# A change to a kernel

A Trainium2 kernel in raw Bass. Each change is traced through the code before it is run; then its result is given, and at the end why.

## The inputs

From the reference program:

~~~python
D_MODEL = 1024
BATCH = 1
SEQ = 256
DEPTH = 2
HEAD_DIM = 64
N_HEADS_SB = 8
N_HEADS_RET = 8
N_HEADS_SWA = 16
N_KV_SWA = 4
WINDOW = 128
Q_BLOCK = 128
RET_CHUNK = 128
ROPE_THETA = 10000.0
N_GROUPS = 4
EXPERTS_PER_GROUP = 8
N_EXPERTS = N_GROUPS * EXPERTS_PER_GROUP
TOP_K_IN_GROUP = 2
D_EXPERT = 512
MOE_BLOCK = 256
EPS = 1e-6
W_SB = N_HEADS_SB * HEAD_DIM
W_RET = N_HEADS_RET * HEAD_DIM
IN_AB = 3 * W_SB + 4 * W_RET
OUT_AB = W_SB + W_RET
W_Q_SWA = N_HEADS_SWA * HEAD_DIM
W_KV_SWA = N_KV_SWA * HEAD_DIM
IN_C = W_Q_SWA + 2 * W_KV_SWA
N_EVEN = (DEPTH + 1) // 2
N_ODD = DEPTH // 2
kernel_name = 'hybrid_sb_retnet_swa_hmoe'
_drawn_inputs = setup_inputs
def setup_inputs(seed: int = 0) -> dict:
    key = jax.random.key(seed)
    ks = jax.random.split(key, 20)
    f32 = jnp.float32
    nrm = lambda k, shape, fan_in: jax.random.normal(k, shape, f32) * (fan_in ** -0.5)
    return {
        'x': jax.random.normal(ks[0], (BATCH, SEQ, D_MODEL), f32),
        'attn_norm_g': 1.0 + 0.02 * jax.random.normal(ks[1], (DEPTH, D_MODEL), f32),
        'ffn_norm_g': 1.0 + 0.02 * jax.random.normal(ks[2], (DEPTH, D_MODEL), f32),
        'w_in_ab': nrm(ks[3], (N_EVEN, D_MODEL, IN_AB), D_MODEL),
        'w_out_ab': nrm(ks[4], (N_EVEN, OUT_AB, D_MODEL), OUT_AB),
        'ret_gn_g': 1.0 + 0.02 * jax.random.normal(ks[5], (N_EVEN, W_RET), f32),
        'w_in_c': nrm(ks[6], (N_ODD, D_MODEL, IN_C), D_MODEL),
        'b_in_c': 0.02 * jax.random.normal(ks[7], (N_ODD, IN_C), f32),
        'sinks': 0.5 * jax.random.normal(ks[8], (N_ODD, N_HEADS_SWA), f32),
        'w_out_c': nrm(ks[9], (N_ODD, W_Q_SWA, D_MODEL), W_Q_SWA),
        'b_out_c': 0.02 * jax.random.normal(ks[10], (N_ODD, D_MODEL), f32),
        'w_group': nrm(ks[11], (DEPTH, D_MODEL, N_GROUPS), D_MODEL),
        'w_expert_router': nrm(ks[12], (DEPTH, D_MODEL, N_EXPERTS), D_MODEL),
        'w_gate': nrm(ks[13], (DEPTH, N_EXPERTS, D_MODEL, D_EXPERT), D_MODEL),
        'w_up': nrm(ks[14], (DEPTH, N_EXPERTS, D_MODEL, D_EXPERT), D_MODEL),
        'w_down': nrm(ks[15], (DEPTH, N_EXPERTS, D_EXPERT, D_MODEL), D_EXPERT),
        'final_norm_g': 1.0 + 0.02 * jax.random.normal(ks[16], (D_MODEL,), f32),
    }
def setup_inputs(seed=0):
    import zlib
    import numpy as np
    out = dict(_drawn_inputs(seed))
    spreads = {}
    factors = {'sinks': 4.896, 'final_norm_g': 2.864}
    for name, (base, spread) in spreads.items():
        noise = np.random.default_rng([zlib.crc32(name.encode()), seed]).standard_normal(out[name].shape)
        drawn = base * np.exp(spread * noise) if base else spread * noise
        out[name] = __import__('jax').numpy.asarray(drawn.astype(out[name].dtype))
    for name, factor in factors.items():
        out[name] = (out[name] * factor).astype(out[name].dtype)
    return out
~~~

## The kernel

This version passes the check below. Parts that the changes do not touch are left out, as marked.

~~~python
from contextlib import ExitStack
import numpy as np
import concourse.bass as bass
from concourse import mybir
F32 = mybir.dt.float32
I32 = mybir.dt.int32
ALU = mybir.AluOpType
ACT = mybir.ActivationFunctionType
AX_X = mybir.AxisListType.X
P = 128
D = 1024
S = 256
NB = S // P
KD = D // P
HD = 64
HALF = 512
DEPTH = 2
SB_HEADS = 8
SB_GROUPS = SB_HEADS // 2
RET_HEADS = 8
# ... lines 21 to 28 left out
EXPERTS = 32
GROUPS = 4
PER_GROUP = EXPERTS // GROUPS
DE = 512
MH = DE // P
CAP = 32
QUAD = P // CAP
PASSES = S // CAP
QUADS = EXPERTS // QUAD
QUAD_UNITS = 3 * QUAD
ROUTER = GROUPS + EXPERTS
RING = 7
# ... lines 41 to 45 left out
LOGIT_PITCH = 64
# ... lines 47 to 50 left out
NORMS = 2 * DEPTH + 1
EARLY = {"ident": 128, "before": 128, "neg_from": 128, "cos": NB * HD, "sin": NB * HD}
LATE = {"router": DEPTH * KD * ROUTER, "gn_gain": 4, "swa_mask": TRI, "slots": CAP, "first4": GROUPS,
        "first8": PER_GROUP, "out_bias": KD}
def by_chunk(rows):
# ... lines 56 to 61 stand in the diff
    f32 = np.float32
    p, c = np.arange(P)[:, None], np.arange(P)[None, :]
    before = (p < c).astype(f32)
    inv = f32(10000.0) ** (-np.arange(0, HD, 2, dtype=f32) / f32(HD))
# ... lines 66 to 69 left out
    gains = by_chunk(np.concatenate([np.stack([attn_norm_g, ffn_norm_g], 1).reshape(2 * DEPTH, D), final_norm_g[None]]))
# ... lines 71 to 83 left out
def hybrid_trunk(nc, b_in_c, sinks, w_gate, w_up, w_down, xT, w_ab, w_c, wo_ab, wo_c, gain_table, early_table,
                 late_table, decay_table, out):
    ctx = ExitStack()
    with ctx:
# ... lines 88 to 90 left out
        def sem(name):
            return ctx.enter_context(nc.semaphore(name))
        ring = sb("ring", [P, RING, UNIT])
        hT = sb("hT", [P, KD, S])
        hg = sb("hg", [P, KD, S])
        hr = sb("hr", [P, NB, KD, P])
        sq_sum = sb("sq_sum", [P, S])
        gains = sb("gains", [P, NORMS, KD])
        early = sb("early", [P, sum(EARLY.values())])
        late = sb("late", [P, sum(LATE.values())])
        ones = sb("ones", [P, P])
# ... lines 102 to 112 left out
        def flat(v):
            return v.rearrange("p a b -> p (a b)")
        pos = [0]
        def carve(*shape, at=None):
            n = int(np.prod(shape))
            lo = pos[0] if at is None else at
            if at is None:
                pos[0] += n
            assert lo + n <= ARENA
            v = arena[:, lo:lo + n]
            if len(shape) == 2:
                v = v.rearrange("p (a b) -> p a b", a=shape[0])
            if len(shape) == 3:
                v = v.rearrange("p (a b c) -> p a b c", a=shape[0], b=shape[1])
            return v
# ... lines 128 to 161 left out
        pos[0] = spare(3)
        c_q, attT = carve(NB, D), carve(KD, S)
# ... lines 164 to 175 stand in the diff
        def small(*shape):
            n = int(np.prod(shape))
# ... lines 178 to 199 left out
        ident, before, neg_from = spot["ident"], spot["before"], spot["neg_from"]
# ... lines 201 to 205 left out
        bank = [ctx.enter_context(nc.psum_tensor(f"bank{i}", [P, HALF], F32)) for i in range(8)]
        gains_in, early_in, late_in = sem("gains_in"), sem("early_in"), sem("late_in")
        x_in = [sem(f"x_in{j}") for j in range(3)]
        first_in = [sem(f"first_unit_in{j}") for j in range(2)]
        decay_in = sem("decay_in")
        rows_in = sem("bias_rows_in")
        ones_set = sem("ones_set")
        dve_step, act_step, pool_step = sem("dve_step"), sem("act_step"), sem("pool_step")
        h_done = sem("h_done")
# ... lines 215 to 220 stand in the diff
        diag_done = sem("diag_done")
        spread_done = sem("spread_done")
        over_rms_done = sem("over_rms_done")
        hr_turned = sem("hr_turned")
# ... lines 225 to 230 stand in the diff
            "gn", "gn_var", "gn_root", "gn_turned", "gn_cat", "out")}
        w_landed = [sem(f"mixer_weights_landed{i}") for i in range(RING)]
        cc = {n: sem("c_" + n) for n in (
            "used", "biased", "rope_swap", "roped", "k_turned", "k", "q_turned", "q", "scores", "masked",
            "prob", "sink", "sink_exp", "inverse", "p_scaled", "p_turned", "pT_even", "pT_odd", "o", "att", "out")}
        parked = [sem(f"parked{i}") for i in range(PARKED)]
        once = {n: sem("routing_" + n) for n in (
            "logits", "gates", "group_less", "group_exp", "second", "second_exp",
            "chosen", "ranked", "fullest", "fullest_row", "rounds")}
        moe = []
# ... lines 241 to 244 left out
            m["landed"] = [sem(f"m{l}_landed{i}") for i in range(LOOP)]
            moe.append(m)
        out_v = out.rearrange("(p k) n -> p k n", k=KD)
# ... lines 248 to 251 left out
        FREE_BANKS = [[2, 3], [0, 1]]
        Y_BANKS = [0, 1, 2, 3]
        C_IN_BANKS = [[6, 7], [2, 3], [6, 7]]
        C_TURN_BANK, C_VALUE_BANK = 0, 1
        RANKS, FULLEST, SUMS = 2 * LOGIT_PITCH, 256, 448
# ... lines 257 to 262 left out
        def slot_in(s):
            return as_in(home(s))
        def slot_out(s):
            return as_out(home(s))
        LOOP_SLOTS = [[2, 3, 4, 5, RING + 3, 6, 0, 1], [4, 5, 6, 0, RING + 3, 1, 2, 3]]
        PARK_SLOTS = [RING, RING + 1, RING + 2]
        FIRST_RING = QUAD_UNITS - PARKED
        def c_slot(u):
            return (6, 0, 1, 2, 3)[u]
        def ring_place(i, j):
            if i == 0:
                v, turns = (j if j < LOOP else j - PARKED), 0
            else:
                which, t = i
                v, turns = FIRST_RING + which * QUAD_UNITS + j, 3 * t
            return v % LOOP, v // LOOP + 1 + turns
# ... lines 279 to 292 left out
        def of_block(t, b):
            return t[:, b * P:(b + 1) * P]
        def quad_rows(t):
            return t.rearrange("p b (s c) -> p b s c", s=QUAD)
        def of_quad(t, i):
            return spread(t[:, :, bass.ds(QUAD * i, QUAD)], CAP)
# ... lines 299 to 306 stand in the diff
            off = (head % 2) * HD
            return t[off:off + HD, head // 2 if chunk is None else chunk, :]
        block = ctx.enter_context(nc.Block())
        @block.sync
        def _(sp):
            def expert_unit(l, e, kind):
                one = bass.ds(e, 1)
                if kind < 2:
                    return (w_gate, w_up)[kind][l, one].rearrange("a (p k) n -> p (a k) n", k=KD)
                return w_down[l, one].rearrange("a (p m) n -> p (a m) n", m=MH)
# ... lines 317 to 320 left out
            def load(l, e, j, k):
                sp.dma_start(view(j, LOOP_SLOTS[l][k]),
                             expert_unit(l, e, j // QUAD)).then_inc(moe[l]["landed"][k], 16)
            def first(l, j):
# ... lines 325 to 327 left out
            def experts(l):
# ... lines 329 to 331 left out
                for k, (e, j) in enumerate(opening):
                    sp.dma_start(home(LOOP_SLOTS[l][k])[:, 0:LOW], expert_flat(l, e, j // QUAD)[:, 0:LOW]).then_inc(m["low_landed"], 16)
                sp.wait_ge(m["used"], 1)
                for k, (e, j) in enumerate(opening):
                    sp.dma_start(home(LOOP_SLOTS[l][k])[:, LOW:UNIT],
                                 expert_flat(l, e, j // QUAD)[:, LOW:UNIT]).then_inc(m["landed"][k], 16)
                for j in range(QUAD - 1, QUAD_UNITS):
                    if j in (3, 7, 8):
                        sp.wait_ge(m["used"], {3: 2, 7: 3, 8: 4}[j])
                    load(l, QUAD + j % QUAD, j, ring_place((0, 0), j)[0])
# ... lines 342 to 354 stand in the diff
                return last
            for j, ks in enumerate(FIRST_CHUNKS):
                sp.dma_start(hT[:, ks, :], xT[:, ks, :]).then_inc(x_in[j], 16)
                sp.dma_start(slot_in(0)[:, ks, :], w_ab[0][:, ks, :]).then_inc((*first_in, w_landed[0])[j], 16)
            for u in range(1, AB_UNITS):
                s = u % RING
                if u >= RING:
                    sp.wait_ge(ab["used"], u - RING + 1)
# ... lines 363 to 382 left out
            last = experts(0)
            for u in range(C_UNITS):
                if u in (0, C_UNITS - 1):
                    sp.wait_ge(moe[0]["used"], 3 * last + (2 if u == 0 else 3))
                if u == 1:
                    for dst, src, n in ((sinks_b[:], sinks, SWA_HEADS), (c_bin, b_in_c, C_IN * HALF)):
                        sp.dma_start(dst, row_bcast(src, n)).then_inc(rows_in, 16)
                if u < C_IN:
                    sp.dma_start(slot_in(c_slot(u)), w_c[u]).then_inc(w_landed[AB_UNITS - RING + u], 16)
                else:
                    sp.dma_start(slot_out(c_slot(u)), wo_c_v[u - C_IN]).then_inc(w_landed[AB_UNITS - RING + u], 16)
            first(1, 0)
            sp.wait_ge(moe[0]["used"], 3 * last + 4)
            first(1, 1)
            for j, u in ((2, 0), (3, 1), (5, 2)):
                sp.wait_ge(cc["used"], u + 1)
                first(1, j)
            sp.wait_ge(cc["roped"], C_IN)
            park(1, 0)
            sp.wait_ge(cc["used"], C_UNITS - 1)
# ... lines 403 to 407 left out
            sp.wait_ge(cc["out"], KD)
            first(1, 7)
# ... lines 410 to 417 stand in the diff
            steps = [0]
            def link(op):
                steps[0] += 1
                op.then_inc(pool_step, 1)
                pool.wait_ge(pool_step, steps[0])
            link(pool.memset(minus_half[:], -0.5))
            pool.memset(ones[:], 1.0).then_inc(ones_set, 1)
            pool.memset(neg_ones[:], -1.0).then_inc(ones_set, 1)
            def inverse_rms(n):
                pool.wait_ge(ms_out, n + 1)
# ... lines 428 to 434 stand in the diff
                op.then_inc(summed, 1)
            inverse_rms(0)
            for v, dst in enumerate((r_q, r_k)):
                pool.wait_ge(ab["rope_mul"], v + 1)
                pool.tensor_tensor(flat(dst), flat(rope_a), flat(rope_b), ALU.add).then_inc(ab["roped"], 1)
# ... lines 440 to 479 left out
                normalise(pair)
            sum_squares(3)
# ... lines 482 to 487 stand in the diff
            def link(op):
                steps[0] += 1
                op.then_inc(act_step, 1)
                act.wait_ge(act_step, steps[0])
            act.dma_start(gains[:].rearrange("p n k -> p (n k)"), gain_table).then_inc(gains_in, 16)
            def scale_chunk(n, k):
                act.activation(hg[:, k, :], hT[:, k, :], ACT.Copy, scale=gains[:, n, k:k + 1]).then_inc(scaled, 1)
# ... lines 495 to 501 stand in the diff
                    if k == ks.start:
                        act.wait_ge(x_in[j], 16)
                scale_chunk(0, k)
# ... lines 505 to 511 left out
            def tokens_out(l):
# ... lines 513 to 517 left out
                for high in range(2):
                    for b in range(NB):
                        act.wait_ge(hr_turned, 4 * l + 2 * high + b + 1)
                        op = act.activation(flat(hr[:, b, 4 * high:4 * high + 4, :]), hr_bank(l, b, high)[:], ACT.Copy,
                                            scale=rstd[:, n, b:b + 1])
# ... lines 523 to 561 left out
            def experts(l):
# ... lines 563 to 576 left out
                def silu(i, first=False):
                    act.wait_ge(m["used"], 3 * i + 1)
# ... lines 579 to 581 left out
                def copy_hidden(i):
                    act.wait_ge(m["h_turned"], i + 1)
# ... lines 584 to 590 stand in the diff
                def take_high(i):
                    act.wait_ge(m["gathered"], 2 * i + 2)
                    act.activation(flat(xeT[:, 4:8, :]), bank[5][:], ACT.Copy).then_inc(m["xe_high"], 1)
# ... lines 594 to 598 left out
                last = act.value_load(rounds[0:1, l, 1:2], min_val=QUADS - 1, max_val=QUADS * PASSES - 1)
# ... lines 600 to 606 left out
                copy_high(last)
                copy_weights(last)
# ... lines 609 to 626 stand in the diff
                    op = act.activation(flat(dst[:, 2 * j:2 * j + 2, :]), bank[banks[j]][:], ACT.Copy, scale=scale)
                op.then_inc(signal, 1)
# ... lines 629 to 662 left out
                if pair == 3:
                    turn_in(cc["q_turned"], 2, c_qT[1], (4, 5), -(HD ** -0.5), cc["q"])
# ... lines 665 to 674 stand in the diff
                return pe.transpose(dst, src, ident)
            def mean_squares(n, t):
                pe.wait_ge(summed, n + 1)
                if n == 0:
                    pe.wait_ge(ones_set, 1)
                for b in range(NB):
                    op = pe.matmul(t[:, SUMS + b:SUMS + b + 1], sq_sum[:, b * P:(b + 1) * P], ones[:, 0:1],
                                   start=(b == 0), stop=True, skip_group_check=True)
                op.then_inc(ms_done, 1)
            def spread_rms(n, t):
                pe.wait_ge(diag_done, n // 4 + 1)
                for b in range(NB):
                    op = pe.matmul(t[:, b * P:(b + 1) * P], ones[:], rms_diag[:, b, :], start=(b == 0), stop=True,
                                   skip_group_check=True)
                op.then_inc(spread_done, 1)
            def project(dst, unit, steps=range(NB * KD)):
                for step in steps:
                    b, k = divmod(step, KD)
                    op = pe.matmul(dst[b][:], hg[:, k, b * P:(b + 1) * P], unit[:, k, :],
                                   start=(k == 0), stop=(k == KD - 1))
                return op
            def stay_busy(n, lhsT, rhs):
                for _ in range(n):
                    pe.matmul(bank[7][:, 0:rhs.shape[1]], lhsT, rhs, start=True, stop=True)
# ... lines 699 to 742 left out
            def stick_sums(g):
# ... lines 744 to 747 left out
                for s in range(2):
                    dst, t = bank[4 + 2 * (g % 2) + s], sb_w[:, 2 * (g % 2) + s, :]
                    for cols, src, m in (((0, S), (0, S), neg_from), ((P, S), (S, TRI), neg_ones[:]),
                                         ((S, TRI), (S, TRI), neg_from)):
                        op = pe.matmul(dst[:, cols[0]:cols[1]], m, t[:, src[0]:src[1]], start=False, stop=True,
                                       skip_group_check=True)
# ... lines 754 to 815 left out
            def out_proj(l, t, unit, part, steps=range(32)):
                for step in steps:
                    k, c = divmod(step, 4)
                    op = pe.matmul(chunk_of(OUT_BANKS[l], k), unit[:, c, k * P:(k + 1) * P], t[:, 4 * part + c, :],
                                   start=(part == 0 and c == 0 and k < 4), stop=(part == 1 and c == 3),
# ... lines 821 to 827 stand in the diff
                    lo = b * LOGIT_PITCH
                    op = pe.matmul(bank[FREE_BANKS[l][0]][:, lo:lo + ROUTER], hg[:, k, b * P:(b + 1) * P],
                                   router[:, l, k, :], start=(k == 0 and b == 0), stop=(k == KD - 1),
                                   skip_group_check=True)
                if k == KD - 1:
                    op.then_inc(once["logits"], 1)
            def turn_rows(l, high):
                for b in range(NB):
                    for k in range(4):
                        op = turn(of_block(hr_bank(l, b, high), k), hg[:, 4 * high + k, b * P:(b + 1) * P])
                    op.then_inc(hr_turned, 1)
# ... lines 839 to 845 stand in the diff
                        logits_of(l, k - 1)
                logits_of(l, KD - 1)
# ... lines 848 to 876 left out
            def experts(l):
# ... lines 878 to 882 left out
                pe.matmul(ranked[:, EXPERTS:NB * EXPERTS], ones[:], one[:, 0:EXPERTS], start=False, stop=True,
                          skip_group_check=True).then_inc(once["ranked"], 1)
# ... lines 885 to 895 left out
                def four(place, kind, dst, lhsT, steps, cols, strips=range(QUAD)):
                    unit = {}
                    for s in strips:
                        j = QUAD * kind + s
                        view = slot_out if kind == 2 else slot_in
                        if place == 0 and 0 <= j - 2 * QUAD < PARKED:
                            pe.wait_ge(parked[j - 2 * QUAD], 16 * (l + 1))
                            unit[s] = view(PARK_SLOTS[j - 2 * QUAD])
                        else:
                            k, loads = ring_place(place, j)
                            pe.wait_ge(m["landed"][k], 16 * loads)
# ... lines 907 to 912 stand in the diff
                        for s in strips:
                            rows = slice(s * CAP, (s + 1) * CAP)
                            op = pe.matmul(dst[rows, :], lhsT[:, q, rows], unit[s][:, q, cols],
                                           start=(q == 0), stop=(q == steps - 1))
                    return op
                def turn_weights(i):
                    pe.wait_ge(m["pick_w"], i)
                    pe.wait_ge(m["hidden"], i)
# ... lines 921 to 971 stand in the diff
                    pe.wait_ge(m["xe"], i + 1)
                    pe.wait_ge(m["xe_high"], i + 1)
                    if not first:
                        pe.wait_ge(m["hT"], i)
                    four(place, 0, bank[6], xeT, KD, slice(0, DE)).then_inc(m["used"], 1)
                    if not first:
                        pe.wait_ge(m["pickT_sb"], i)
# ... lines 979 to 983 left out
                    else:
                        four(place, 1, bank[7], xeT, KD, slice(0, DE)).then_inc(m["used"], 1)
                    if not first:
                        pe.wait_ge(m["y_low"], i)
                        pe.wait_ge(m["y_high"], i)
                    if not final:
                        gather(i + 1)
                    pe.wait_ge(m["hidden"], i + 1)
# ... lines 992 to 1005 stand in the diff
                    four(place, 2, bank[4], e_hT, MH, slice(0, HALF)).then_inc(m["down_low"], 1)
                    four(place, 2, bank[5], e_hT, MH, slice(HALF, D)).then_inc(m["used"], 1)
                gather(0)
                pe.wait_ge(once["fullest"], l + 1)
                pe.transpose(bank[FREE_BANKS[l][0]][0:1, FULLEST:FULLEST + P], fullest, ident).then_inc(once["fullest_row"], 1)
# ... lines 1011 to 1014 left out
                last = pe.value_load(rounds[0:1, l, 1:2], min_val=QUADS - 1, max_val=QUADS * PASSES - 1)
                half = pe.value_load(rounds[0:1, l, 3:4], min_val=QUADS // 2 - 1, max_val=QUADS * PASSES // 2 - 1)
                quad(2, (1, 0))
                with pe.Fori(1, half) as t:
                    quad(2 * t + 1, (0, t))
                    quad(2 * t + 2, (1, t))
# ... lines 1021 to 1032 stand in the diff
            pe.wait_ge(cc["roped"], 1)
            for c in range(4):
# ... lines 1035 to 1037 left out
            project(bank[2:4], slot_in(c_slot(1)), range(12, 16)).then_inc(cc["used"], 1)
# ... lines 1039 to 1073 left out
            def swa_values(pair):
                cols = slice(pair // 2 * HD, (pair // 2 + 1) * HD)
# ... lines 1076 to 1111 left out
            for pair in range(1, SWA_HEADS // 2):
# ... lines 1113 to 1123 left out
                if pair == 4:
                    op.then_inc(cc["used"], 1)
                swa_values(pair)
# ... lines 1127 to 1134 stand in the diff
            def link(op):
# ... lines 1136 to 1148 stand in the diff
                        op.then_inc(summed, 1)
                    else:
                        op.then_inc(dve_step, 1)
                        steps[0] += 1
            def mean_out(n, t):
                dve.wait_ge(ms_done, n + 1)
                dve.tensor_scalar(ms[:, n, :], t[:, SUMS:SUMS + NB], EPS, None, ALU.add).then_inc(ms_out, 1)
            def rms_diagonal(n):
                dve.wait_ge(rooted, n + 1)
                for b in range(NB):
# ... lines 1159 to 1165 stand in the diff
            for b in range(NB):
                dve.tensor_scalar(r_cos[:, b, :], cos[:, b, :], rstd[:, 0, b:b + 1], None, ALU.mult)
                dve.tensor_scalar(r_sin[:, b, :], sin[:, b, :], rstd[:, 0, b:b + 1], None, ALU.mult)
            dve.wait_ge(spread_done, 1)
            dve.tensor_copy(over_rms, bank[5][:, 0:S])
            dve.tensor_scalar(over_rms_q, bank[5][:, 0:S], HD ** -0.5, None, ALU.mult).then_inc(over_rms_done, 1)
# ... lines 1172 to 1246 left out
            for b in range(NB):
                rows = heads_of[0][:, b * RET_HEADS:(b + 1) * RET_HEADS, :]
# ... lines 1249 to 1254 left out
            def residual(k, banks, bias=False):
                if bias:
                    op = dve.scalar_tensor_tensor(out=hT[:, k, :], in0=chunk_of(banks, k), scalar=out_bias[:, k:k + 1],
                                                  in1=hT[:, k, :], op0=ALU.add, op1=ALU.add)
                else:
                    op = dve.tensor_tensor(hT[:, k, :], hT[:, k, :], chunk_of(banks, k), ALU.add)
                op.then_inc(h_done, 1)
# ... lines 1262 to 1267 left out
            def experts(l):
                m = moe[l]
                dve.wait_ge(once["logits"], l + 1)
                rows = bank[FREE_BANKS[l][0]][:, 0:NB * LOGIT_PITCH].rearrange("p (b n) -> p b n", b=NB)
# ... lines 1272 to 1290 left out
                dve.tensor_reduce(e_max2, e_rest, AX_X, ALU.max).then_inc(once["second"], 1)
# ... lines 1292 to 1327 left out
                dve.tensor_tensor(gate_all[:], e_gate1.rearrange("p b g e -> p b (g e)"),
                                  e_gate2.rearrange("p b g e -> p b (g e)"), ALU.add).then_inc(once["gates"], 1)
                def take_low(i):
                    dve.wait_ge(m["gathered"], 2 * i + 1)
                    dve.tensor_copy(flat(xeT[:, 0:4, :]), bank[4][:]).then_inc(m["xe"], 1)
                def hidden(i):
                    dve.wait_ge(m["silu"], i + 1)
                    dve.wait_ge(m["used"], 3 * i + 2)
# ... lines 1336 to 1342 stand in the diff
                for j in range(1, PASSES):
                    op = dve.tensor_scalar(more[0:1, j - 1:j], fullest_all[0:1], CAP * j + 0.5, float(QUADS),
                                           ALU.is_ge, ALU.mult)
# ... lines 1346 to 1357 left out
                last = dve.value_load(rounds[0:1, l, 1:2], min_val=QUADS - 1, max_val=QUADS * PASSES - 1)
                with dve.Fori(1, last) as i:
                    copy_low(i)
                    one_hot(i + 1)
                    hidden(i)
# ... lines 1363 to 1377 stand in the diff
            dve.wait_ge(rooted, 3)
            def add_bias(u):
                heads = SB_HEADS if u else KV_HEADS
                w = heads * HD
                dve.wait_ge(cc["used"], u + 1)
# ... lines 1383 to 1449 left out
                copy_odd(pair - 1)
                inverse(pair)
# ... lines 1452 to 1465 stand in the diff
    import concourse.bacc as bacc
# ... lines 1467 to 1472 stand in the diff
    arrays["wo_ab"], arrays["wo_c"] = (chunk_columns(np.asarray(inputs[n])[0]) for n in ("w_out_ab", "w_out_c"))
    arrays["gain_table"], arrays["early_table"], arrays["late_table"], arrays["decay_table"] = tables(
        *(np.asarray(inputs[name]) for name in _TABLED))
    args = [nc.dram_tensor(name, a.shape, F32, kind="ExternalInput").ap() for name, a in arrays.items()]
    args.append(nc.dram_tensor("out", (D, S), F32, kind="ExternalOutput").ap())
# ... lines 1478 to 1480 left out
~~~

## The check

Each version is built for the chip and then run in the instruction-level simulator with its race detector on. The run must end, and the outputs must be finite and agree with the reference within bounds. A version can fail by a data race, a semaphore race, a deadlock, NaN or inf, wrong values, a read of memory that it has not written, or a refusal by the build. The simulator fills memory that was never written with NaN and refuses most reads of bytes that still belong to an earlier tile.

## Change 1, to the kernel above

~~~diff
--- before.py
+++ after.py
@@ -56,6 +56,8 @@
     return rows.reshape(-1, P, KD).transpose(1, 0, 2).reshape(P, -1)
 def chunk_columns(w):
     return np.ascontiguousarray(w.reshape(D, P, KD).transpose(0, 2, 1).reshape(D, D))
+def down_by_chunk(w):
+    return np.ascontiguousarray(w.reshape(DEPTH, EXPERTS, DE, P, KD).swapaxes(3, 4).reshape(DEPTH, EXPERTS, DE, D))
 def column_units(w, cols):
     return np.ascontiguousarray(np.stack([w[:, c:c + HALF].reshape(P, KD, HALF) for c in cols]))
 def tables(attn_norm_g, ffn_norm_g, final_norm_g, ret_gn_g, w_group, w_expert_router, b_out_c):
@@ -164,12 +166,12 @@
         pos[0] = 0
         pick, pick_w = carve(NB, P), carve(NB, P)
         e_h, e_hT = carve(DE), carve(MH, P)
-        pick_wT, low_wT = carve(S), carve(S)
-        last_wT = [low_wT, flat(pick)]
+        pick_wT = carve(S)
         assert pos[0] <= DESK
         xeT = hg[:].rearrange("p k n -> p (k n)")[:, 0:KD * P].rearrange("p (k n) -> p k n", k=KD)
         e_y = hg[:].rearrange("p k n -> p (k n)")[:, KD * P:KD * P + D].rearrange("p (k c) -> p k c", k=KD)
-        last_y = [xeT, e_y]
+        last_y = xeT.rearrange("p (e j) n -> p e j n", e=QUAD)
+        last_wT = e_y.rearrange("p (e j) n -> p e (j n)", e=QUAD)
         squared = hr[:].rearrange("p b k c -> p (b k c)").rearrange("p (k n) -> p k n", k=KD)
         outT = squared
         spent = [0]
@@ -215,6 +217,7 @@
         scaled = sem("scaled")
         squares = sem("squares")
         summed = sem("summed")
+        dve_chunks = sem("dve_chunks")
         ms_done = sem("ms_done")
         ms_out = sem("ms_out")
         rooted = sem("rooted")
@@ -225,6 +228,7 @@
         hr_done = sem("hr_done")
         out_ready = sem("out_ready")
         out_done = sem("out_done")
+        last_out = sem("last_out")
         ab = {n: sem("ab_" + n) for n in (
             "used", "qk_evac", "act_evac", "rope_mul", "roped", "z", "log1p", "softplus", "cum", "expw",
             "weights", "av", "cat", "rq_turned", "rk_turned", "rq", "rk", "inner", "decayed", "ret_o", "oT", "ret_turned",
@@ -299,8 +303,10 @@
         before2 = before.unsqueeze(1).broadcast_to([P, 2, P])
         def chunk_of(banks, k):
             return bank[banks[k % 4]][:, (k // 4) * S:(k // 4 + 1) * S]
-        def by_partition(t):
-            return t[:].rearrange("p (c k) -> p k c", k=KD)
+        SQUARES = [0, KD, 2 * KD, 2 * KD + KD // 2, 3 * KD + KD // 2]
+        SCALED = SQUARES
+        ACT_CHUNKS, DVE_CHUNKS = (0, 4, 1, 5), (2, 6, 3, 7)
+        ACT_LAST, DVE_LAST = (0, 4, 1, 5, 2, 6), (3, 7)
         def hr_bank(l, b, high):
             return bank[(FREE_BANKS[l][1], OUT_BANKS[l][0])[b] if high else 4 + b]
         def head_rows(t, head, chunk=None):
@@ -342,13 +348,19 @@
                 sp.wait_ge(once["rounds"], l + 1)
                 last = sp.value_load(rounds[0:1, l, 1:2], min_val=QUADS - 1, max_val=QUADS * PASSES - 1)
                 half = sp.value_load(rounds[0:1, l, 3:4], min_val=QUADS // 2 - 1, max_val=QUADS * PASSES // 2 - 1)
+                def last_unit(e, k):
+                    for rows, landed in ((slice(0, MH // 2), m["low_landed"]), (slice(MH // 2, MH), m["landed"][k])):
+                        sp.dma_start(slot_out(LOOP_SLOTS[l][k])[:, rows, :], expert_unit(l, e, 2)[:, rows, :]).then_inc(landed, 16)
                 def quad(i, which):
                     for j in range(QUAD_UNITS):
                         e = (i % QUADS) * QUAD + j % QUAD
                         sp.compute_val(e * (D * DE) * 4)
                         if j % QUAD == 0:
                             sp.wait_ge(m["used"], 3 * i - 1 + j // QUAD)
-                        load(l, e, j, ring_place((which, 0), j)[0])
+                        if which == 0 and j == QUAD_UNITS - 1:
+                            last_unit(e, ring_place((which, 0), j)[0])
+                        else:
+                            load(l, e, j, ring_place((which, 0), j)[0])
                 with sp.Fori(1, half + 1) as t:
                     quad(2 * t, 1)
                     quad(2 * t + 1, 0)
@@ -410,8 +422,11 @@
             first(1, 4)
             experts(1)
             for j in range(KD // 2):
-                sp.wait_ge(out_ready, j + 1)
-                sp.dma_start(out_v[:, 2 * j:2 * j + 2, :], outT[:, 2 * j:2 * j + 2, :]).then_inc(out_done, 16)
+                if j < 3:
+                    sp.wait_ge(out_ready, j + 1)
+                else:
+                    sp.wait_ge(last_out, 1)
+                sp.dma_start(out_v[:, j:KD:4, :], outT[:, j:KD:4, :]).then_inc(out_done, 16)
             sp.wait_ge(out_done, 16 * (KD // 2))
         @block.gpsimd
         def _(pool):
@@ -428,7 +443,7 @@
                 pool.tensor_tensor(rstd[:, n, :], ms[:, n, :], minus_half[:, 0:NB], ALU.pow).then_inc(rooted, 1)
             def sum_squares(n):
                 for k in range(1, KD):
-                    pool.wait_ge(squares, KD * n + k + 1)
+                    pool.wait_ge(squares, SQUARES[n] + k + 1)
                     op = pool.tensor_tensor(sq_sum[:], sq_sum[:] if k > 1 else squared[:, 0, :], squared[:, k, :], ALU.add)
                     if k < KD - 1:
                         link(op)
@@ -482,6 +497,11 @@
             inverse_rms(3)
             experts(1)
             inverse_rms(4)
+            pool.wait_ge(dve_chunks, KD)
+            pool.wait_ge(spread_done, 3)
+            for k in DVE_LAST:
+                op = pool.tensor_tensor(outT[:, k, :], hg[:, k, :], bank[7][:, 0:S], ALU.mult)
+            op.then_inc(last_out, 1)
         @block.scalar
         def _(act):
             steps = [0]
@@ -495,7 +515,7 @@
             def square_chunk(n, k):
                 act.activation(squared[:, k, :], hT[:, k, :], ACT.Square, scale=D ** -0.5).then_inc(squares, 1)
             def wait_chunk(n, k):
-                act.wait_ge(h_done, KD * (n - 1) + k + 1)
+                act.wait_ge(h_done, KD * (n // 2) + k + 1)
             act.wait_ge(gains_in, 16)
             for k in range(KD):
                 for j, ks in enumerate(FIRST_CHUNKS):
@@ -584,7 +604,7 @@
                     act.activation(flat(e_hT), bank[6][:], ACT.Copy).then_inc(m["hT"], 1)
                 def copy_high(i):
                     act.wait_ge(m["used"], 3 * i)
-                    act.activation(e_y[:, :, CAP * 2:P], by_partition(bank[5]), ACT.Copy).then_inc(m["y_high"], 1)
+                    act.activation(flat(e_y[:, 4:8, :]), bank[5][:], ACT.Copy).then_inc(m["y_high"], 1)
                 def copy_weights(i):
                     act.wait_ge(m["pickT"], i)
                     act.activation(pick_wT, bank[7][:, 0:S], ACT.Copy).then_inc(m["pickT_sb"], 1)
@@ -609,18 +629,24 @@
                 silu(last)
                 act.wait_ge(m["pickT"], n)
                 for pair in range(2):
-                    op = act.activation(last_wT[pair], bank[5][:, pair * S:(pair + 1) * S], ACT.Copy)
+                    op = act.activation(flat(last_wT[:, 2 * pair:2 * pair + 2, :]), bank[4 + pair][:], ACT.Copy)
                 op.then_inc(m["pickT_sb"], 1)
                 copy_hidden(last)
-                for pair in range(2):
-                    act.wait_ge(m["used"], 3 * last + 3 + pair)
-                    act.activation(last_y[pair][:, :, CAP * 2:P], by_partition(bank[5]), ACT.Copy).then_inc(m["y_high"], 1)
+                for e in range(QUAD):
+                    act.wait_ge(m["used"], 3 * last + 3 + e)
+                    act.activation(last_y[:, e, 1, :], bank[5][:, 0:P], ACT.Copy).then_inc(m["y_high"], 1)
+                act.wait_ge(m["combined"], 1)
             experts(0)
-            for k in range(KD):
-                wait_chunk(2, k)
-                scale_chunk(2, k)
-            for k in range(KD):
-                square_chunk(2, k)
+            def scale_out(n, k):
+                act.activation(hg[:, k, :], chunk_of(Y_BANKS, k), ACT.Copy, scale=gains[:, n, k:k + 1]).then_inc(scaled, 1)
+            def square_out(k):
+                act.activation(squared[:, k, :], chunk_of(Y_BANKS, k), ACT.Square, scale=D ** -0.5).then_inc(squares, 1)
+            for k in ACT_CHUNKS:
+                scale_out(2, k)
+            for k in ACT_CHUNKS:
+                act.activation(hT[:, k, :], chunk_of(Y_BANKS, k), ACT.Copy)
+            for k in ACT_CHUNKS:
+                square_out(k)
             def turn_in(done, n, dst, banks, scale, signal):
                 act.wait_ge(done, n)
                 for j in range(2):
@@ -665,10 +691,10 @@
             copy_even(SWA_HEADS // 2 - 1)
             attended(SWA_HEADS // 2 - 1)
             experts(1)
-            for k in range(KD):
-                wait_chunk(4, k)
-                square_chunk(4, k)
-                scale_chunk(4, k)
+            for k in ACT_LAST:
+                square_out(k)
+            for k in ACT_LAST:
+                scale_out(4, k)
         @block.tensor
         def _(pe):
             def turn(dst, src):
@@ -821,7 +847,7 @@
                                    skip_group_check=True)
                 return op
             def logits_of(l, k):
-                pe.wait_ge(scaled, KD * (2 * l + 1) + k + 1)
+                pe.wait_ge(scaled, SCALED[2 * l + 1] + k + 1)
                 if k == 0:
                     pe.wait_ge(late_in, 16)
                 for b in range(NB):
@@ -839,7 +865,7 @@
             def out_proj_high(l, t, unit, done, chunks=range(4)):
                 for k in range(KD):
                     if k >= 4:
-                        pe.wait_ge(h_done, KD * 2 * l + k - 3)
+                        pe.wait_ge(h_done, KD * l + k - 3)
                     op = out_proj(l, t, unit, 1, [4 * k + c for c in chunks])
                     op.then_inc(done, 1)
                     if k > 0:
@@ -907,6 +933,8 @@
                             unit[s] = view(LOOP_SLOTS[l][k])
                     if place == 0 and kind == 2:
                         pe.wait_ge(m["low_landed"], 16 * QUAD)
+                    if place != 0 and place[0] == 0 and kind == 2:
+                        pe.wait_ge(m["low_landed"], 16 * (place[1] + QUAD + 1))
                     for q in range(steps):
                         if place == 0 and kind == 0 and q == LOW // DE:
                             op.then_inc(m["low_used"], 1)
@@ -921,51 +949,56 @@
                     for b in range(NB):
                         op = turn(of_block(bank[7], b), pick_w[:, b, :])
                     op.then_inc(m["pickT"], 1)
-                def combine(i, first=False):
+                def residual():
+                    for k in range(KD):
+                        pe.matmul(chunk_of(Y_BANKS, k), ident, hT[:, k, :], start=k < 4, stop=False, skip_group_check=True)
+                def combine(i):
                     pe.wait_ge(m["y_low"], i)
                     pe.wait_ge(m["y_high"], i)
                     pe.wait_ge(m["pickT_sb"], i)
                     for k in range(KD):
-                        pe.matmul(chunk_of(Y_BANKS, k), e_y[:, k, :], pick_wT, start=first and k < 4, stop=False,
+                        pe.matmul(chunk_of(Y_BANKS, k), e_y[:, k, :], pick_wT, start=False, stop=False,
                                   skip_group_check=True)
-                def last_down(pair, t):
-                    unit = []
-                    for j in (2 * QUAD + 2 * pair, 2 * QUAD + 2 * pair + 1):
-                        k, loads = ring_place((0, t), j)
+                def last_down(e, t):
+                    k, loads = ring_place((0, t), 2 * QUAD + e)
+                    unit = slot_out(LOOP_SLOTS[l][k])
+                    if e == QUAD - 1:
+                        pe.wait_ge(m["low_landed"], 16 * (t + QUAD + 1))
+                    else:
                         pe.wait_ge(m["landed"][k], 16 * loads)
-                        unit.append(slot_out(LOOP_SLOTS[l][k]))
-                    for b, signal in ((4, m["down_low"]), (5, m["used"])):
-                        if pair == 0 and b == 5:
-                            pe.wait_ge(m["pickT_sb"], n)
-                        if pair:
-                            pe.wait_ge(m["y_low" if b == 4 else "y_high"], n)
-                        cols = slice((b - 4) * HALF, (b - 3) * HALF)
-                        for q in range(MH // 2):
-                            for s in range(QUAD):
-                                e = 2 * pair + s // 2
-                                mh = MH // 2 * (s % 2) + q
-                                op = pe.matmul(bank[b][s * CAP:(s + 1) * CAP, :], e_hT[:, mh, e * CAP:(e + 1) * CAP],
-                                               unit[s // 2][:, mh, cols], start=(q == 0), stop=(q == MH // 2 - 1))
-                        op.then_inc(signal, 1)
+                    if e == 0:
+                        pe.wait_ge(m["pickT_sb"], n)
+                    else:
+                        pe.wait_ge(m["y_low"], last + e)
+                        pe.wait_ge(m["y_high"], last + e)
+                    for steps in (range(0, MH // 2), range(MH // 2, MH)):
+                        if e == QUAD - 1 and MH - 1 in steps:
+                            pe.wait_ge(m["landed"][k], 16 * loads)
+                        for j, signal in enumerate((m["down_low"], m["used"])):
+                            for q in steps:
+                                for s in range(QUAD):
+                                    c = s + 4 * j
+                                    op = pe.matmul(bank[4 + j][s * CAP:(s + 1) * CAP, 0:P], e_hT[:, q, e * CAP:(e + 1) * CAP],
+                                                   unit[:, q, c * P:(c + 1) * P], start=(q == 0), stop=(q == MH - 1))
+                            if MH - 1 in steps:
+                                op.then_inc(signal, 1)
                 def last_weights():
                     pe.wait_ge(m["pick_w"], n)
-                    for pair in range(2):
+                    for e in range(QUAD):
                         for b in range(NB):
                             for s in range(QUAD):
-                                e = 2 * pair + s // 2
-                                op = pe.matmul(of_block(bank[5], 2 * pair + b)[s * CAP:(s + 1) * CAP, :],
+                                op = pe.matmul(of_block(bank[4 + e // 2], 2 * (e % 2) + b)[s * CAP:(s + 1) * CAP, :],
                                                pick_w[:, b, e * CAP:(e + 1) * CAP], ident, start=True, stop=True)
                     op.then_inc(m["pickT"], 1)
-                def last_combine(pair):
-                    pe.wait_ge(m["y_low"], n + pair)
-                    pe.wait_ge(m["y_high"], n + pair)
-                    for k in range(KD):
-                        if pair and k >= 4:
-                            pe.wait_ge(h_done, KD * (2 * l + 1) + k - 3)
-                        op = pe.matmul(chunk_of(Y_BANKS, k), last_y[pair][:, k, :], last_wT[pair], start=False, stop=pair == 1,
-                                       skip_group_check=True)
-                        if pair:
-                            op.then_inc(m["combined"], 1)
+                def last_combine(e):
+                    for j, ready in enumerate((m["y_low"], m["y_high"])):
+                        pe.wait_ge(ready, n + e)
+                        for s in range(QUAD):
+                            rows = slice(s * CAP, (s + 1) * CAP)
+                            op = pe.matmul(chunk_of(Y_BANKS, s + 4 * j), last_y[rows, e, j, :], last_wT[rows, e, :],
+                                           start=False, stop=e == QUAD - 1, skip_group_check=True)
+                    if e == QUAD - 1:
+                        op.then_inc(m["combined"], 1)
                 def quad(i, place, first=False, second=False, final=False):
                     if not first:
                         turn_weights(i)
@@ -992,14 +1025,17 @@
                     for mh in range(MH):
                         op = turn(of_block(bank[6], mh), e_h.rearrange("t (p m) -> t m p", m=MH)[:, mh, :])
                     op.then_inc(m["h_turned"], 1)
+                    if second:
+                        residual()
                     if not first and not final:
-                        combine(i, first=second)
+                        combine(i)
                     pe.wait_ge(m["hT"], i + 1)
                     if final:
-                        last_down(0, half)
-                        last_combine(0)
-                        last_down(1, half)
-                        last_combine(1)
+                        for e in range(QUAD):
+                            if e:
+                                stay_busy(4, ident, last_y[:, 0, 0, :])
+                            last_down(e, half)
+                            last_combine(e)
                         return
                     pe.wait_ge(m["xe"], i + 2)
                     pe.wait_ge(m["xe_high"], i + 2)
@@ -1021,12 +1057,17 @@
                 quad(last, (0, half), final=True)
             experts(0)
             pe.wait_ge(w_landed[AB_UNITS - RING + 0], 32)
-            for step in range(NB * KD):
-                if step < KD:
-                    pe.wait_ge(scaled, KD * 2 + step + 1)
-                if step == KD:
-                    mean_squares(2, bank[5])
-                op = project([bank[j] for j in C_IN_BANKS[0]], slot_in(c_slot(0)), range(step, step + 1))
+            chunks = [k for both in zip(ACT_CHUNKS, DVE_CHUNKS) for k in both]
+            for b in range(NB):
+                for i, k in enumerate(chunks):
+                    if b == 0 and i % 2 == 0:
+                        pe.wait_ge(scaled, SCALED[2] + i // 2 + 1)
+                    if b == 0 and i % 2:
+                        pe.wait_ge(dve_chunks, i // 2 + 1)
+                    if b == 1 and i == KD // 2:
+                        mean_squares(2, bank[5])
+                    op = pe.matmul(bank[C_IN_BANKS[0][b]][:], hg[:, k, b * P:(b + 1) * P], slot_in(c_slot(0))[:, k, :],
+                                   start=(i == 0), stop=(i == KD - 1))
             op.then_inc(cc["used"], 1)
             pe.wait_ge(w_landed[AB_UNITS - RING + 1], 32)
             project(bank[2:4], slot_in(c_slot(1)), range(0, 12))
@@ -1127,8 +1168,17 @@
             pe.wait_ge(cc["att"], SWA_HEADS // 2)
             out_proj_high(1, attT, slot_out(c_slot(4)), cc["out"], range(3, 4))
             experts(1)
-            mean_squares(4, bank[4])
+            for i, k in enumerate(ACT_LAST[0:4] + DVE_LAST + ACT_LAST[4:6]):
+                if k in ACT_LAST:
+                    pe.wait_ge(squares, SQUARES[4] + ACT_LAST.index(k) + 1)
+                else:
+                    pe.wait_ge(dve_chunks, KD // 2 + DVE_LAST.index(k) + 1)
+                for b in range(NB):
+                    op = pe.matmul(bank[4][:, SUMS + b:SUMS + b + 1], squared[:, k, b * P:(b + 1) * P], ones[:, 0:1],
+                                   start=(i == 0 and b == 0), stop=(i == KD - 1), skip_group_check=True)
+            op.then_inc(ms_done, 1)
             spread_rms(4, bank[5])
+            spread_rms(4, bank[7])
         @block.vector
         def _(dve):
             steps = [0]
@@ -1136,13 +1186,13 @@
                 steps[0] += 1
                 op.then_inc(dve_step, 1)
                 dve.wait_ge(dve_step, steps[0])
-            def sum_squares(n, k):
+            def sum_squares(k):
                 if k == 1:
-                    dve.wait_ge(squares, KD * n + 2)
+                    dve.wait_ge(squares, 2)
                     dve.tensor_tensor(sq_sum[:], squared[:, 0, :], squared[:, 1, :], ALU.add).then_inc(dve_step, 1)
                     steps[0] += 1
                 if k > 1:
-                    dve.wait_ge(squares, KD * n + k + 1)
+                    dve.wait_ge(squares, k + 1)
                     dve.wait_ge(dve_step, steps[0])
                     op = dve.tensor_tensor(sq_sum[:], sq_sum[:], squared[:, k, :], ALU.add)
                     if k == KD - 1:
@@ -1159,7 +1209,7 @@
                     op = dve.tensor_scalar(rms_diag[:, b, :], ident, rstd[:, n, b:b + 1], None, ALU.mult)
                 op.then_inc(diag_done, 1)
             for k in range(KD):
-                sum_squares(0, k)
+                sum_squares(k)
             mean_out(0, bank[4])
             dve.wait_ge(early_in, 16)
             rms_diagonal(0)
@@ -1336,7 +1386,7 @@
                     dve.tensor_tensor(e_h, e_h, bank[7][:], ALU.mult).then_inc(m["hidden"], 1)
                 def copy_low(i):
                     dve.wait_ge(m["down_low"], i)
-                    dve.tensor_copy(e_y[:, :, 0:CAP * 2], by_partition(bank[4])).then_inc(m["y_low"], 1)
+                    dve.tensor_copy(flat(e_y[:, 0:4, :]), bank[4][:]).then_inc(m["y_low"], 1)
                 take_low(0)
                 dve.wait_ge(once["fullest_row"], l + 1)
                 link(dve.tensor_reduce(fullest_all[0:1], bank[FREE_BANKS[l][0]][0:1, FULLEST:FULLEST + P], AX_X, ALU.max))
@@ -1363,15 +1413,29 @@
                     take_low(i + 1)
                 copy_low(last)
                 hidden(last)
-                for pair in range(2):
-                    dve.wait_ge(m["down_low"], n + pair)
-                    dve.tensor_copy(last_y[pair][:, :, 0:CAP * 2], by_partition(bank[4])).then_inc(m["y_low"], 1)
-                for k in range(KD):
-                    dve.wait_ge(m["combined"], k + 1)
-                    residual(k, Y_BANKS)
-                for k in range(KD):
-                    sum_squares(2 * l + 2, k)
+                for e in range(QUAD):
+                    dve.wait_ge(m["down_low"], n + e)
+                    dve.tensor_copy(last_y[:, e, 0, :], bank[4][:, 0:P]).then_inc(m["y_low"], 1)
+                dve.wait_ge(m["combined"], 1)
             experts(0)
+            for k in DVE_CHUNKS:
+                dve.tensor_scalar(hg[:, k, :], chunk_of(Y_BANKS, k), gains[:, 2, k:k + 1], None, ALU.mult).then_inc(dve_chunks, 1)
+            for k in DVE_CHUNKS:
+                op = dve.tensor_copy(hT[:, k, :], chunk_of(Y_BANKS, k))
+            link(op)
+            for k in DVE_CHUNKS:
+                op = dve.scalar_tensor_tensor(out=squared[:, k, :], in0=hT[:, k, :], scalar=1.0 / D, in1=hT[:, k, :],
+                                              op0=ALU.mult, op1=ALU.mult)
+            link(op)
+            link(dve.tensor_tensor(sq_sum[:], squared[:, 2, :], squared[:, 6, :], ALU.add))
+            link(dve.tensor_tensor(sq_sum[:], sq_sum[:], squared[:, 3, :], ALU.add))
+            link(dve.tensor_tensor(sq_sum[:], sq_sum[:], squared[:, 7, :], ALU.add))
+            for i, k in enumerate(ACT_CHUNKS):
+                dve.wait_ge(squares, SQUARES[2] + i + 1)
+                op = dve.tensor_tensor(sq_sum[:], sq_sum[:], squared[:, k, :], ALU.add)
+                if i < KD // 2 - 1:
+                    link(op)
+            op.then_inc(summed, 1)
             mean_out(2, bank[5])
             dve.wait_ge(rows_in, 32)
             link(dve.tensor_scalar(sink_neg[:], sinks_b[:], -1.0, None, ALU.mult))
@@ -1452,14 +1516,21 @@
             copy_odd(SWA_HEADS // 2 - 1)
             mixer_out(1, cc["out"])
             experts(1)
+            for k in DVE_LAST:
+                op = dve.tensor_copy(hT[:, k, :], chunk_of(Y_BANKS, k))
+            link(op)
+            for k in DVE_LAST:
+                dve.scalar_tensor_tensor(out=squared[:, k, :], in0=hT[:, k, :], scalar=1.0 / D, in1=hT[:, k, :],
+                                         op0=ALU.mult, op1=ALU.mult).then_inc(dve_chunks, 1)
+            for k in DVE_LAST:
+                dve.tensor_scalar(hg[:, k, :], hT[:, k, :], gains[:, 4, k:k + 1], None, ALU.mult).then_inc(dve_chunks, 1)
             mean_out(4, bank[4])
             rms_diagonal(4)
             dve.wait_ge(spread_done, 2)
-            dve.wait_ge(scaled, NORMS * KD)
             by = bank[5][:, 0:S].unsqueeze(1).broadcast_to([P, 2, S])
-            for j in range(KD // 2):
-                ks = slice(2 * j, 2 * j + 2)
-                dve.tensor_tensor(outT[:, ks, :], hg[:, ks, :], by, ALU.mult).then_inc(out_ready, 1)
+            for j in range(3):
+                dve.wait_ge(scaled, SCALED[4] + 2 * j + 2)
+                dve.tensor_tensor(outT[:, j:KD:4, :], hg[:, j:KD:4, :], by, ALU.mult).then_inc(out_ready, 1)
 _INS = ["b_in_c", "sinks", "w_gate", "w_up", "w_down"]
 _TABLED = ["attn_norm_g", "ffn_norm_g", "final_norm_g", "ret_gn_g", "w_group", "w_expert_router", "b_out_c"]
 def kernel(**inputs):
@@ -1467,6 +1538,7 @@
     from concourse.bass_utils import run_bass_kernel_spmd
     nc = bacc.Bacc("TRN2", target_bir_lowering=False, num_devices=1, dynamic_dma_scratch_size=1024)
     arrays = {f"in_{name}": np.ascontiguousarray(inputs[name]) for name in _INS}
+    arrays["in_w_down"] = down_by_chunk(np.asarray(inputs["w_down"]))
     arrays["xT"] = np.ascontiguousarray(np.asarray(inputs["x"])[0].T.reshape(P, KD, S))
     arrays["w_ab"] = column_units(np.asarray(inputs["w_in_ab"])[0], range(0, AB_IN * HALF, HALF))
     arrays["w_c"] = column_units(np.asarray(inputs["w_in_c"])[0], C_COLS)
~~~

### Trace

1. Hunks in order.
- `down_by_chunk` permutes `w_down` columns on the host; `kernel()` installs it.
- `low_wT` goes; `last_y` aliases `xeT` and `last_wT` aliases `e_y`, both inside `hg`.
- New semaphores: `dve_chunks`, `last_out`.
- `SQUARES`/`SCALED` and chunk lists are added; `by_partition` is dropped.
- SP: `last_unit` splits the final down unit between `low_landed` and `landed`; the output goes out as chunk pairs (j, j+4), the last gated by `last_out`.
- Pool: new square thresholds; two tail products from `hg` and `bank[7]` into `outT`.
- ACT: contiguous evacuations, four-way last quad, `scale_out`/`square_out` from the Y banks.
- PE: new thresholds, a `low_landed` wait, `residual`, `last_down`, `last_weights`, `last_combine`, chunk-ordered projection, norm-4 sums by matmul, a second `spread_rms`.
- DVE: chunk work out of the Y banks, new tail.

2. Does `down_by_chunk` match the new evacuation? Column c = p*8+k of the old weight moves to k*128+p. `flat(e_y[:, 4:8, :])` from `bank[5]` then holds chunks 4 to 7, each with 128 model coordinates. In `last_down`, `c = s + 4 * j` takes columns `c*P`, the same chunk order, and `last_combine` pairs rows of strip s with chunk s+4j. The layout agrees.

3. Do the square and scale counts fit? `SQUARES` is [0, 8, 16, 20, 28]. Norms 0 and 1 give 8 each, norm 2 gives 4 on ACT, norm 3 gives 8, norm 4 gives 6. Norm 2's DVE waits are 17 to 20. Norm 3's Pool waits run from 20+2 to 20+8. PE at norm 4 waits 29 to 34. `scaled` has the same sums; the DVE tail waits 28+2, 28+4 and 28+6 = 34. These close.

4. Do the `h_done` thresholds follow the lost residual adds? `residual(k, Y_BANKS)` is gone, so only mixer adds count: 8 per layer. `KD * (n // 2)` gives 0 for n=1 and 8 for n=3; `KD * l + k - 3` gives 0 or 8 plus 1 to 4. These agree.

5. `dve_chunks`: four scales at norm 2, then two squares and two scales at norm 4, total 8. PE's waits are 1 to 4, then 5 and 6; Pool waits `KD` = 8. All reachable, with one incrementing engine.

6. `spread_done`: one from norm 0, then `spread_rms(4, bank[5])` gives 2 and `spread_rms(4, bank[7])` gives 3. Each passes `diag_done` at 4//4+1 = 2. DVE waits 2, Pool waits 3. The count is reachable.

7. Is the new Pool instruction legal? The line is `pool.tensor_tensor(outT[:, k, :], hg[:, k, :], bank[7][:, 0:S], ALU.mult)` under `@block.gpsimd`. `bank` is built by `ctx.enter_context(nc.psum_tensor(f"bank{i}", [P, HALF], F32))`, so the second input is PSUM, with no copy to SBUF between. The Trainium skill's PSUM page states that GpSimd cannot touch PSUM at all, with no read port, and that any GpSimd op with a PSUM operand fails the compiler back end's verifier. The visible Pool instructions elsewhere read `ms`, `minus_half`, `squared`, `sq_sum`, `rope_a` and `rope_b`, not a bank. The instruction is emitted unconditionally, for k = 3 and 7, whatever the inputs. The build should refuse it.

8. Could an engine choice move it off Pool? It is written on `pool`, not on an engine-agnostic name, and this kernel is raw. Nothing printed reroutes it. Step 7 stands.

9. Does the new `low_landed` wait count? `opening` is defined in left-out lines; `enumerate(opening)` fills k = 0 upward, the following loads start at j=3 with k = (9+3)%8 = 4, and place 0 waits `16 * QUAD`, so four entries and 64 are what the printed lines suggest. Each `last_unit` adds 16, once per trip of `sp.Fori(1, half + 1)`. By the upper ends used elsewhere (`pe.Fori(1, half)` followed by place `(0, half)`), the SP loop makes trips 1 to `half`. The total is then 64 + 16*half. The final wait is `16 * (t + QUAD + 1)` with t = `half`: 64 + 16*half + 16, one DMA too many.

10. At the other end, place (0, 0), kind 2, waits 80. Its unit j=11 comes by plain `load`, adding nothing to `low_landed`. The next increment comes at quad i=3, j=11, after SP has waited for `used` at 3*3-1+2 = 10. Quad 0 gives 3 and quad 1 stops before its third increment, so 10 is not reached. With four opening units this is a hang in quad 1. It can be met only by a run; a fifth `low_landed` increment in the left-out lines would undo it.

11. Are the other new operands legal? ACT and DVE read the Y banks, one PSUM input each, which is allowed. DVE's `in0=hT`, `in1=hT` are both SBUF, starting at partition 0. `outT[:, j:KD:4, :]` is two chunks at a four-chunk stride along the free dimension. `last_combine` contracts over rows `s*CAP` to `(s+1)*CAP` of both operands, starts 0, 32, 64, 96, which are row groups.

12. Might `last_combine` row tiles collide in a bank? Strips s = 0 to 3 go to chunks s+4j, banks `Y_BANKS[s]`, a different bank per strip, so adjacent row tiles write separate banks. With j=1, strip s returns to the same bank from the same row tile. Different row tiles do not meet in one bank here.

13. The tail reads `outT`, which is `squared`, itself `hr`. PE reads `squared` for the sums before `ms_done`; the DVE and Pool writes follow it through `ms_out`, `rooted`, `diag_done` and `spread_done`. That order closes.

14. Two faults stand. The Pool product with a `bank[7]` operand is refused for any input, before anything runs. The `low_landed` count probably hangs a run, though it leans on unseen lines and comes later. The forecast is a refusal by the build over the GpSimd read of PSUM; the hang is the runner-up should that operand slip through.

Verdict before the run: the build refuses it (chance of passing: 2 in 100).

### Result

The version was refused by the build.

~~~text
ValueError: I-656 (InstTensorTensor): ins[1], tensor 'bank7', is in PSUM, which the Pool engine (nc.gpsimd) cannot read or write, and the compiler refuses it. Issue this instruction on nc.vector or nc.scalar, or give it a tensor in SBUF
  line 1550, in kernel: hybrid_trunk(nc, *args)
  line 431, in hybrid_trunk: @block.gpsimd
  line 503, in _: op = pool.tensor_tensor(outT[:, k, :], hg[:, k, :], bank[7][:, 0:S], ALU.mult)
~~~

## Trying a fix

Step 7 found it: I-656's `ins[1]`, `bank7`, is the Pool product's second input at line 503. ACT must copy that spread into SBUF first; idle `sq_sum` fits and keeps Pool's share. Step 9's likely surplus `low_landed` count and two early SP `first(1, …)` loads are mended too.

~~~diff
--- before.py
+++ after.py
@@ -404,6 +404,7 @@
                 else:
                     sp.dma_start(slot_out(c_slot(u)), wo_c_v[u - C_IN]).then_inc(w_landed[AB_UNITS - RING + u], 16)
+            sp.wait_ge(moe[0]["used"], 3 * last + 4)
             first(1, 0)
-            sp.wait_ge(moe[0]["used"], 3 * last + 4)
+            sp.wait_ge(moe[0]["used"], 3 * last + 5)
             first(1, 1)
             for j, u in ((2, 0), (3, 1), (5, 2)):
@@ -499,7 +500,7 @@
             inverse_rms(4)
             pool.wait_ge(dve_chunks, KD)
-            pool.wait_ge(spread_done, 3)
+            pool.wait_ge(scaled, SCALED[4] + len(ACT_LAST) + 1)
             for k in DVE_LAST:
-                op = pool.tensor_tensor(outT[:, k, :], hg[:, k, :], bank[7][:, 0:S], ALU.mult)
+                op = pool.tensor_tensor(outT[:, k, :], hg[:, k, :], sq_sum[:], ALU.mult)
             op.then_inc(last_out, 1)
         @block.scalar
@@ -696,4 +697,6 @@
             for k in ACT_LAST:
                 scale_out(4, k)
+            act.wait_ge(spread_done, 3)
+            act.activation(sq_sum[:], bank[7][:, 0:S], ACT.Copy).then_inc(scaled, 1)
         @block.tensor
         def _(pe):
@@ -935,5 +938,5 @@
                         pe.wait_ge(m["low_landed"], 16 * QUAD)
                     if place != 0 and place[0] == 0 and kind == 2:
-                        pe.wait_ge(m["low_landed"], 16 * (place[1] + QUAD + 1))
+                        pe.wait_ge(m["low_landed"], 16 * (place[1] + QUAD))
                     for q in range(steps):
                         if place == 0 and kind == 0 and q == LOW // DE:
@@ -964,5 +967,5 @@
                     unit = slot_out(LOOP_SLOTS[l][k])
                     if e == QUAD - 1:
-                        pe.wait_ge(m["low_landed"], 16 * (t + QUAD + 1))
+                        pe.wait_ge(m["low_landed"], 16 * (t + QUAD))
                     else:
                         pe.wait_ge(m["landed"][k], 16 * loads)
~~~

Pool now reads SBUF only, after ACT's 35th `scaled` increment. Place (0, t) waits for 64 + 16*t, what SP's split loads supply if `opening` likely has four entries. `first(1, 0)` refills slot 4 and `first(1, 1)` slot 5, likely the last quad's second and third down units, now freed at 3 * last + 4 and + 5. A left-out use of `by_partition`, or another count, could still fail the run. Chance of passing: 72 in 100.

The patched version passed the check.

The run confirms the patch as a whole, though not on a chip: Pool multiplies from `sq_sum`, and chunks 3 and 7 stay its work. It cures the fault. The price is one ACT copy that Pool must await. The copy need not be ACT's: VectorE can read PSUM and write SBUF too. The `low_landed` hunks and the later `first(1, 0)` and `first(1, 1)` waits rest on left-out lines (`opening`, `first`, `PARKED`); no run tested any of them alone, so their need is unproven.

## Why change 1 failed

The deciding rule is the PSUM page's: GpSimd has no port to PSUM, for reads or writes. Before the change, the printed Pool instructions took no bank as an operand. For the runner-up the rule is that a wait may ask only for increments that its producer can issue without the waiter's own later work; with four opening units, `QUAD + 1` asks for one DMA too many.

On a chip. The build refuses this version, so no program exists and nothing reaches a chip.

The trace in hindsight. The forecast was right. Step 7 decided it, naming the engine, the operand and the rule, and step 8 ruled out a reroute.

The second fault, steps 9 and 10, was never run by itself. It rested on left-out lines for the size of `opening`. With four opening units, the wait at t = `half` asks 64 + 16*half + 16 against 64 + 16*half posted. The patched version asks `QUAD` in place of `QUAD + 1` at both waits and passes, which agrees with a count of four. A pass alone does not prove that the old count would have hung.

The trace did not weigh SP's refills of layer 1 against the change from two pairs to four units in the last quad. `used` at 3 * last + 3 now marks one unit as read, where it marked two. The patch moves `first(1, 0)` and `first(1, 1)` one count later each; whether the earlier counts would have raced was not run.

To carry over. When a change puts a compute instruction on the Pool queue, check the memory of every operand, inputs and output: Pool can neither read nor write a tensor from `nc.psum_tensor`. Work that reads one must go to VectorE or ScalarE, or the tensor must be copied to SBUF by one of them first.
